# A change to a kernel

A Trainium2 kernel in Tile. Each change is traced through the code before it is run; then its result is given, and at the end why.

## The inputs

From the reference program:

~~~python
D_MODEL = 1024
BATCH = 1
SEQ = 512
DEPTH = 1
D_MIX = 2 * D_MODEL
D_CONV = D_MIX // 2
D_LRU = D_MIX - D_CONV
CONV_GROUPS = 8
LRU_HEADS = 8
LRU_HEAD_DIM = D_LRU // LRU_HEADS
CONV_KERNEL = 31
SHORT_CONV = 4
LRU_C = 8.0
D_IN = 3 * D_CONV + 2 * D_LRU
EPS = 1e-6
N_META = 16
GRID_W = 64
Q_BLOCK = 128
ROPE_THETA = 10000.0
MLA_HEADS = 4
Q_LORA = 256
KV_LORA = 128
NOPE_DIM = 128
ROPE_DIM = 64
V_DIM = 128
QK_DIM = NOPE_DIM + ROPE_DIM
GQA_HEADS = 4
GQA_KV_HEADS = 2
GQA_DIM = 128
AXIAL_HALF = GQA_DIM // 2
MLA_WIDTH = MLA_HEADS * V_DIM
GQA_WIDTH = GQA_HEADS * GQA_DIM
MIX_WIDTH = MLA_WIDTH + GQA_WIDTH
IN_SPLITS = (Q_LORA, KV_LORA, ROPE_DIM, GQA_HEADS * GQA_DIM, GQA_KV_HEADS * GQA_DIM, GQA_KV_HEADS * GQA_DIM)
IN_COLS = sum(IN_SPLITS)
IN_OFFSETS = tuple(int(o) for o in np.cumsum(IN_SPLITS)[:-1])
N_EXPERTS = 32
TOP_K = 4
D_FF = D_MODEL
SWIGLU_LIMIT = 7.0
SWIGLU_ALPHA = 1.702
RMS_EPS = 1e-6
LN_EPS = 1e-5
DEEPNORM_ALPHA = (2.0 * DEPTH) ** 0.25
def setup_inputs(seed=0):
    out = dict(first_inputs(seed))
    for name, value in second_inputs(seed + 1).items():
        if name != "x":
            out[name + "_2"] = value
    return out
def setup_inputs(seed=0):
    import zlib
    import numpy as np
    out = dict(_drawn_inputs(seed))
    spreads = {}
    factors = {'dw_b': 4.444,
     'cln_b': 6.888,
     'pw2_b': 3.803,
     'br': 8.0,
     'bi': 4.67,
     'g_q_a_2': 4.67,
     'g_q_gqa_2': 5.606,
     'g_k_gqa_2': 5.089,
     'b_router_2': 3.538,
     'b_gate_up_2': 8.0,
     'b_down_2': 6.41,
     'ln2_b_2': 2.853}
    for name, (base, spread) in spreads.items():
        noise = np.random.default_rng([zlib.crc32(name.encode()), seed]).standard_normal(out[name].shape)
        drawn = base * np.exp(spread * noise) if base else spread * noise
        out[name] = __import__('jax').numpy.asarray(drawn.astype(out[name].dtype))
    for name, factor in factors.items():
        out[name] = (out[name] * factor).astype(out[name].dtype)
    return out
~~~

## The kernel

This version passes the check below. Parts that the changes do not touch are left out, as marked.

~~~python
from contextlib import ExitStack
import numpy as np
import concourse.bass as bass
import concourse.tile as tile
from concourse import mybir
from concourse._compat import with_exitstack
F32 = mybir.dt.float32
F32R = mybir.dt.float32r
BF16 = mybir.dt.bfloat16
I32 = mybir.dt.int32
AF = mybir.ActivationFunctionType
OP = mybir.AluOpType
# ... lines 13 to 17 left out
NK = S + NM
HK = NK // 2
# ... lines 20 to 30 left out
STATIC = 1
PAIRS = (3, 9)
SMALL = (1, 2, 4, 6, 8, 10, 12, 14, 16, 18, 20, 22, 24, 26, 27, 28, 29, 30, 31)
TINY = (1, 4, 10)
DR_V, DR_LX, DR_G, DR_S, DR_0 = 8, 2, 1, 6, 3
def _tables():
# ... lines 37 to 56 left out
    sq[:, 2] = (p[:, None] < p[None, :])
    sq[:, 3] = p[None, :] + f(BIG)
    sq[:, 4, 0] = p
    sq[:, 4, 1:33] = np.arange(32)[None, :]
    sq[:, 4, 33:65] = (p[:, None] % 32 == np.arange(32)[None, :])
    sq[:, 4, 65] = p % 32
    sq[:, 4, 66:70] = (p[:, None] // 32 == np.arange(4)[None, :])
    assert NE - 1 in SMALL and NE - 1 not in TINY
    moe = np.zeros((128, 72 + NE), f)
# ... lines 66 to 72 stand in the diff
    moe[:, 66] = least[p % NE]
    moe[:, 67:67 + NE] = least
    moe[:64, 68 + NE] = moe[64:, 70 + NE] = 1.0
    return {"t_rope": np.ascontiguousarray(rope.astype(f)), "t_sq": sq, "t_moe": moe}
class Weights:
    def __init__(self, nc, pools, slots):
# ... lines 79 to 85 stand in the diff
    def ready(self):
        return self.raw and self.raw[0][-1] == self.used
    def issue(self):
        if not self.todo:
            return
        loads, split, n, pieces, at = self.todo.pop(0)
        pool, tag = slot = self.slots.pop(0)
        t = pool.tile([128, 2048], F32, tag=tag, name="wraw", bufs=1)
        for view, src in loads:
            self.nc.sync.dma_start(out=view(t), in_=src() if callable(src) else src)
        self.raw.append((t, split, n, pieces, slot, at))
        self.raw.sort(key=lambda r: r[-1])
    def prefetch(self):
        while self.slots and self.todo:
            self.issue()
    def split(self):
        t, s, n, pieces, slot, _ = self.raw.pop(0)
        self.used += 1
        if not s:
            self.part.append((t, slot))
            return
        raw = (t, slot)
        if s != "both":
            self.slots.append(slot)
        pool, tag = slot = self.parts.pop(0)
        self.parts.append(slot)
        hi = pool.tile([128, 2048], F32R, tag=tag + "h", name="whi", bufs=1)
        lo = pool.tile([128, 2048], F32R, tag=tag + "l", name="wlo", bufs=1)
        self.part.append((hi, lo, *raw) if s == "both" else (hi, lo))
        def piece(i):
            c = slice(n * i // pieces, n * (i + 1) // pieces)
            self.nc.scalar.copy(out=hi[:, c], in_=t[:, c])
            self.nc.vector.tensor_tensor(out=lo[:, c], in0=t[:, c], in1=hi[:, c].bitcast(F32), op=OP.subtract)
            if i == pieces - 1 and s != "both":
                self.issue()
# ... lines 121 to 128 stand in the diff
    def beyond(self, n):
        while self.ready() and len(self.part) < n:
            if self.raw[0][1] and sum(not isinstance(u[1], tuple) for u in self.part) > 1:
                break
            self.split()
    def get(self, ahead=1):
        self.ahead(1 + ahead)
        return self.part.pop(0)
@with_exitstack
def block_kernel(ctx, tc, A, out, dbg=None, upto=99):
# ... lines 139 to 151 left out
    def psa(name="pa", shape=(128, 512)):
        return ps[0].tile(list(shape), F32, tag="a", name=name, bufs=ps[1])
    def pss(name="pss"):
        return ps[0].tile([128, 2, 512], F32, tag="s", name=name, bufs=ps[2])
    def warm(n, r):
        o = psa("warm")
        for i in range(n):
            pe.matmul(o, r[:, 0:128], r[:, 0:512], start=True, stop=True)
    def mm3(o, l, r, first, last):
        (lh, ll), (rh, rl) = l, r
        pe.matmul(o, lh, rh, start=first, stop=False)
        pe.matmul(o, lh, rl, start=False, stop=False)
        pe.matmul(o, ll, rh, start=False, stop=last)
    def split(pl, src, shape, tag, bufs=None, hi_engine=None):
        hi = pl.tile(shape, F32R, tag=tag + "h", name=tag + "h", bufs=bufs)
        lo = pl.tile(shape, F32R, tag=tag + "l", name=tag + "l", bufs=bufs)
        split_to(hi, lo, src)
        return hi, lo
    def split_to(hi, lo, src):
        act.copy(out=hi, in_=src)
        dve.tensor_tensor(out=lo, in0=src, in1=hi.bitcast(F32), op=OP.subtract)
    def bcast(v, pl, tag, bufs=None):
        t = pl.tile([128, D], F32, tag=tag, name=tag, bufs=bufs)
# ... lines 175 to 177 left out
    W = Weights(nc, wp, [(wp, f"wraw{i}") for i in range(RAW)])
    def flat(t):
# ... lines 180 to 182 left out
    def kn(k, n):
        return lambda t: t[:, :k * n].rearrange("p (k n) -> p k n", k=k)
    mod_w, w_in, w_out = A["mod_w"][0], A["w_in"][0], A["w_out"][0]
    def add_cols(w, c0, n=256):
        W.add((kn(8, n), w[:, c0:c0 + n].rearrange("(k p) n -> p k n", p=128)), n=8 * n)
    for c in range(8):
        nh = 2 if c == 0 else 1
        W.add(*[(lambda t, q_=q_, a=a, m=8 // nh: k8(t)[:, m * a:m * a + m, 128 * q_:128 * q_ + 128],
                 w_in[1024 // nh * a:1024 // nh * (a + 1), 1024 * q_ + 128 * c:1024 * q_ + 128 * c + 128]
                 .rearrange("(k p) n -> p k n", p=128)) for a in range(nh) for q_ in range(2)], pieces=nh)
    def add_gates(i):
        W.add(*[(lambda t, q_=q_: t[:, 256 * q_:256 * q_ + 256].rearrange("p (h e) -> p h e", h=2),
                 A[w][0, 2 * i:2 * i + 2].rearrange("h p e -> p h e")) for q_, w in enumerate(("wr", "wi"))], split=False)
# ... lines 196 to 201 left out
    for i in range(4):
        add_cols(A["pw2_w"][0], 256 * i)
        W.add((kn(2, 1024), mod_w[256 * i:256 * i + 256, 2048:3072].rearrange("(k p) n -> p k n", p=128)), split=False)
    for i in range(8):
        W.add((kn(2, 1024), w_out[256 * i:256 * i + 256, :].rearrange("(k p) n -> p k n", p=128)))
# ... lines 207 to 219 left out
    W.add((kn(1, 1024), w_kvb.rearrange("(k p) n -> p k n", p=128)), n=1024)
    b_gu, b_dn = A["b_gate_up_2"][0], A["b_down_2"][0]
    for hf in range(2):
        for g in (1, 0):
            W.add((kn(4, 512), w_o[512 * g:512 * g + 512, 512 * hf:512 * hf + 512]
                   .rearrange("(k p) n -> p k n", p=128)))
        if hf == 0:
            W.add(*[(lambda t, q_=q_: t[32 * q_:32 * q_ + 32, 0:D].rearrange("e (g n) -> e g n", g=2),
                     b_gu.rearrange("e (g c n) -> e g c n", g=2, c=2)[:, :, q_ // 2, :]) for q_ in range(4)],
                  *[(lambda t, q_=q_: t[32 * q_:32 * q_ + 32, D:D + 512], b_dn[:, 512 * (q_ // 2):512 * (q_ // 2) + 512])
                    for q_ in range(4)], split=False)
# ... lines 231 to 237 stand in the diff
    PLACES = [(p, k) for p, its_ in enumerate(PASSES) for k in range(len(its_))]
    PASS_OF = [p for p, _ in PLACES]
    def units(b):
# ... lines 241 to 254 stand in the diff
            add_unit(p, dn, u, of)
    FIRST = lambda e: (w_gu[0], w_dn[0])
    for p, dn, u in units(0):
        add_unit(p, dn, u, FIRST)
    for u in range(4):
        add_unit(0, True, u, FIRST, 8)
    stA, pX, st = ExitStack(), ExitStack(), ExitStack()
    pB = st.enter_context(tc.tile_pool(name="pB", bufs=1))
# ... lines 263 to 272 left out
    for k in range(8):
# ... lines 274 to 277 left out
        mod_u.append(t)
# ... lines 279 to 283 left out
    def row_load(i, r0, src):
        t = R3 if i == 3 else R[:, i, :]
        pool.dma_start(out=t[r0:r0 + src.shape[0], :], in_=src)
# ... lines 287 to 293 left out
    W.prefetch()
# ... lines 295 to 308 left out
    def columns(i):
        pt = psa("ptr")
        pe.transpose(pt[:, 0:128], R3 if i == 3 else R[:, i, :], ident)
        act.copy(out=C[:, i, :], in_=pt[:, 0:128])
# ... lines 313 to 329 left out
    ptc = psa("ptc")
# ... lines 331 to 343 left out
    for k in range(8):
        pt = psa("ptx")
        for i in range(4):
            pe.transpose(pt[:, 128 * i:128 * i + 128], xt[i][:, 128 * k:128 * k + 128], ident)
        act.copy(out=nT[:, k, :], in_=pt)
    for i in range(3):
        columns(i)
    for q_ in range(4):
        mod_add(7, 512 * q_, 512 * q_ + 512)
    W.ahead(1)
    for hf in range(2):
        pm = pss("pm")
# ... lines 356 to 366 left out
    hl = pB.tile([128, 8, S], F32R, tag="hl", name="hl")
# ... lines 368 to 372 left out
    for k in range(8):
        split_to(hh[:, k, :], hl[:, k, :], nT[:, k, :])
# ... lines 375 to 383 left out
    pY = stY.enter_context(tc.tile_pool(name="pY", bufs=1, side="right"))
    pA = stA.enter_context(tc.tile_pool(name="pA", bufs=1))
# ... lines 386 to 417 left out
    acc = pY.tile([128, 8, NK], F32, tag="acc", name="acc")[:, :, 0:S]
# ... lines 419 to 426 left out
    VV = 13
# ... lines 428 to 432 left out
    def add_up(c):
        summed.append(c)
        if len(summed) == 2:
            pool.tensor_tensor(out=csum, in0=acc[:, summed[0], :], in1=acc[:, c, :], op=OP.add)
        elif len(summed) > 2:
            pool.tensor_tensor(out=csum, in0=csum, in1=acc[:, c, :], op=OP.add)
    def conv31(c):
        v, st_ = vt[c], {}
        np_ = 30 if c in POOL_CONV else POOL_TAPS.get(c, 0)
        def start():
            st_["o"] = acc[:, c, :] if np_ == 30 else pss("pc")[:, 0, :]
            act.activation(out=st_["o"], in_=v[:, 30:30 + S], func=AF.Identity, scale=dw_col(30, c),
                           bias=dw_b[:, c:c + 1])
        def tap(j):
            dve.scalar_tensor_tensor(out=acc[:, c, :] if j == 29 and not np_ else st_["o"], in0=v[:, j:j + S],
                                     scalar=dw_col(j, c), in1=st_["o"], op0=OP.mult, op1=OP.add)
        def pool_tap(j):
            pr_ = spare[1][:, 2 * S:3 * S].bitcast(F32) if j or np_ == 30 else acc[:, c, :]
# ... lines 451 to 512 left out
    def gate_weights():
        t, slot = W.get(0)
# ... lines 515 to 519 left out
    def lru_gates(p):
        wri = gw.pop(0)
        for c in (2 * p, 2 * p + 1):
# ... lines 523 to 525 left out
            ix = ixs[c] = vv("ixs")[:, 0:S]
# ... lines 527 to 548 left out
    def gate_acc(i):
        wg, slot = W.get(0)
# ... lines 551 to 600 left out
        for q_ in range(2):
# ... lines 602 to 613 left out
    cl = pB.tile([128, 8, S], F32R, tag="hl", name="cl")
    for c in range(8):
        split_to(ch[:, c, :], cl[:, c, :], acc[:, c, :])
    yc = pY.tile([128, 8, NK], F32, tag="acc", name="yc")[:, :, 0:S]
    def yparts(u):
        ys = []
        for n in (2 * u, 2 * u + 1):
            src = yc[:, n, :] if n < 8 else ylru[:, n - 8, :]
            ys.append([pA.tile([128, S + 32], F32R, tag="vv", name="yb", bufs=VV)[:, 0:S] for _ in range(2)])
# ... lines 623 to 656 left out
    x2 = pB.tile([128, 4, D], F32, tag="hl", name="x2")
# ... lines 658 to 660 left out
        for q_ in range(2):
# ... lines 662 to 701 left out
    for slot in extra:
# ... lines 703 to 706 left out
    hT = [pY.tile([128, 8, NK], F32R, tag=t, name=n) for t, n in (("acc", "hTh"), ("ylru", "hTl"))]
# ... lines 708 to 719 left out
        for q_ in range(2):
# ... lines 721 to 736 left out
    def h_T(i):
        for a in range(2):
            pt = psa("pth")
# ... lines 740 to 742 left out
    def meta_T():
        pt = psa("pthm")
# ... lines 745 to 772 left out
    scr = pB.tile([128, 8, S], F32, tag="hl", name="scr").rearrange("p a b -> p (a b)")
# ... lines 774 to 814 left out
        for q_ in range(2):
# ... lines 816 to 829 left out
    def normed(zc, c0):
        o = pss("pbc")
        for i in range(5):
            m = 128 if i < 4 else NM
            f0 = 128 * i
            while f0 < 128 * i + m:
                f1 = min(128 * i + m, HK if f0 < HK else NK)
                q_ = f0 // HK
# ... lines 838 to 945 left out
        live = []
# ... lines 947 to 979 left out
        for q_ in range(2):
            mm3(pk[:, q_, 0:HK], [t[:, 256 * hd:256 * hd + 128] for t in wkv],
                [t[:, HK * q_:HK * q_ + HK] for t in kvn[0]], True, True)
        kn_[hd] = [pG.tile([128, NK], F32R, tag=f"kgp{hd % 2}{t}", name="kn") for t in "hl"]
# ... lines 984 to 986 left out
    def scores(hd, i):
        if hd >= 4:
            parts, sc = [(qgp[hd - 4], kgp[(hd - 4) // 2], 0, 128)], hd - 2
        else:
            b0 = 64 * (hd % 2)
            parts, sc = [(qn_[hd], kn_[hd], 0, 128), (qr[hd // 2], kr[0], b0, b0 + 64)], 1
        s_ = pss("psc")
        for q_ in range(2):
# ... lines 995 to 1012 left out
    def probs_T(hd, kt):
        m = 128 if kt < 4 else NM
        pt = psa("ptp")
# ... lines 1016 to 1032 left out
            osp.extend(pB.tile([128, 8, S], F32R, tag=t, name=n) for t, n in (("hl", "osh"), ("hh", "osl")))
# ... lines 1034 to 1045 left out
    def g_first(pair):
        if pair == 0:
# ... lines 1048 to 1050 left out
            pPs.append(st1.enter_context(tc.tile_pool(name="pP", bufs=1, side="right")))
# ... lines 1052 to 1067 left out
    sums = psa("sums")
# ... lines 1069 to 1073 left out
    staggered(vgs[3:] + [g_ahead()] + latent + [steps[x] for x in "K0 K1 Q0 Q1 Q2 Q3 A0 A1 F0 F1 S0 V1 S1 V2 S2 S3".split()])
# ... lines 1075 to 1077 left out
    for s_, hd in enumerate(heads):
        for kt in range(5):
# ... lines 1080 to 1089 left out
            pend.append((hd, kt))
            if ended:
                weighed(ended.pop())
            if len(pend) > LAG:
                values(*pend[0])
                if pend.pop(0)[1] == 4:
                    ended.append(heads[s_ - (kt < LAG)])
# ... lines 1097 to 1104 left out
    def o_scales():
        pso = psa("pso")
# ... lines 1107 to 1116 left out
    pK = ctx.enter_context(tc.tile_pool(name="pK", bufs=1, side="right"))
# ... lines 1118 to 1127 left out
    W.parts.insert(0, (pK, "wpart2"))
    W.slots += [(pK, f"wraw{RAW + i}") for i in range(RAWK)]
    W.prefetch()
    l1b = bcast(A["ln1_b_2"], pC, "l1b")
    xg2 = [pK.tile([128, D], F32, name=f"xg{i}") for i in range(2)]
    moe = pK.tile([128, 72 + NE], F32, name="moe")
    sp.dma_start(out=moe, in_=A["t_moe"])
    bias_p = pK.tile([128, D + 512], F32R, name="bias_p")
    def biases():
        t, slot = W.get(0)
# ... lines 1138 to 1141 left out
        for r in (32, 96):
            dve.tensor_tensor(out=bias_p[r:r + 32], in0=t[r:r + 32], in1=bias_p[r:r + 32].bitcast(F32), op=OP.subtract)
        W.release(slot)
    def add_bias(o, se, g, b=bias_p):
        for c in range(2):
            r = slice(64 * c, 64 * c + 64)
            pe.matmul(o[c], se[r], b[r, 512 * g:512 * g + 512], start=True, stop=False)
# ... lines 1149 to 1151 left out
    selr = pK.tile([128, NE], F32R, name="selr")
    act.copy(out=selr, in_=sq5[:, 4, 33:65])
    aux = pK.tile([128, 5, 4, NE], BF16, name="aux")
    for i in range(4):
        dve.memset(aux[:, 0, i, :], 128.0 * i - S)
    dve.tensor_copy(out=aux[:, 1], in_=sq5[:, 4, 0:1].unsqueeze(2).to_broadcast([128, 4, NE]))
# ... lines 1158 to 1161 left out
    def router_terms():
        p_ = pss("prt")[:, 0, :]
        for k in range(8):
            pe.matmul(p_[:, 0:NE], l1bc[:, k:k + 1].to_broadcast([128, 128]), rw[:, k, :], start=(k == 0), stop=(k == 7))
        dve.tensor_tensor(out=rw, in0=rw, in1=l1gc.unsqueeze(2).to_broadcast([128, 8, NE]), op=OP.mult)
# ... lines 1167 to 1191 left out
    def logits_T(i):
        pt = pss("pth1")
        hT1[i] = xg2[i % 2].rearrange("p (k n) -> p k n", k=8)
        for a in range(2):
            for k in range(4):
                pe.transpose(pt[:, a, 128 * k:128 * k + 128], hr[:, i, 512 * a + 128 * k:512 * a + 128 * k + 128], ident)
        for a in range(2):
            act.copy(out=hT1[i][:, 4 * a:4 * a + 4, :], in_=pt[:, a, :].rearrange("p (k n) -> p k n", k=4))
    plg = {}
    def logits(i):
        plg[i] = psa("plog")
# ... lines 1203 to 1219 left out
    for hf in range(2):
# ... lines 1221 to 1223 left out
        for i in range(4):
            pa, pb = psa("pwa"), psa("pwb")
            for g, p_, w in ((1, pb, wb), (0, pa, wa)):
# ... lines 1227 to 1236 left out
            for g, p_ in ((1, pb), (0, pa)):
# ... lines 1238 to 1243 left out
                if i:
                    top4(i - 1)
                else:
                    W.ahead(1)
            elif i == 1:
                biases()
            elif i == 2:
                W.ahead(1)
# ... lines 1252 to 1257 stand in the diff
    top4(3)
    affine1(3)
    pp_ = psa("ppos")
    for i in range(4):
        for j in range(i + 1):
            pe.matmul(pp_[:, NE * i:NE * i + NE], trib[:, 0 if j == i else 1], sel[:, j, :], start=(j == 0), stop=(j == i))
    for j in range(4):
        pe.matmul(pp_[:, 4 * NE:5 * NE], trib[:, 1], sel[:, j, :], start=(j == 0), stop=(j == 3))
# ... lines 1266 to 1271 left out
    posb = pK.tile([128, 4, NE], F32, name="posb")
    dve.scalar_tensor_tensor(out=posb, in0=sel, scalar=BIG, in1=pp_[:, 0:4 * NE].rearrange("p (i e) -> p i e", i=4),
                             op0=OP.mult, op1=OP.add)
    gs = pC.tile([128, 4], F32, name="gs")
    gf = pK.tile([128, 4, NE], F32, name="gf")
    def gates():
# ... lines 1278 to 1280 left out
        dve.scalar_tensor_tensor(out=gf, in0=gate, scalar=1.0 / ALPHA,
                                 in1=gs.unsqueeze(2).to_broadcast([128, 4, NE]), op0=OP.mult, op1=OP.mult)
    iotab = sq5[:, 3, :]
    nsl = [0]
    def onehot(place, nt=1):
        oh = pK.tile([128, 4, 128], BF16, tag="oh", name="oh", bufs=2)
        if nt > 1:
            w = 128 // nt
            dims = [128, 4, nt, w]
            dve.tensor_tensor(out=oh.rearrange("p i (h n) -> p i h n", h=nt),
                              in0=iotab[:, 0:w].unsqueeze(1).unsqueeze(1).to_broadcast(dims),
                              in1=place.unsqueeze(3).to_broadcast(dims), op=OP.is_equal)
            return oh
        dve.tensor_tensor(out=oh, in0=iotab.unsqueeze(1).to_broadcast([128, 4, 128]),
                          in1=place.to_broadcast([128, 4, 128]), op=OP.is_equal)
        return oh
    def rows_at(oh, cols, c0=0, c1=5):
        pi_ = psa("pidx")
        for i in range(4):
            pe.matmul(pi_[:, c0:c1], oh[:, i, :], cols(i)[:, c0:c1], start=(i == 0), stop=(i == 3))
        pi2 = pK.tile([128, 5], F32, tag="pi2", name="pi2", bufs=4)
        dve.tensor_copy(out=pi2[:, c0:c1], in_=pi_[:, c0:c1])
        return pi2
    def rows_of(pi_, nt=1):
        ix = pK.tile([128, 1], I32, tag="ix", name="ix", bufs=6)
        to = pK.tile([128, 1], F32, tag="tok", name="tok", bufs=2) if nt > 1 else ix
        dve.scalar_tensor_tensor(out=to, in0=pi_[:, 0:1], scalar=float(S), in1=pi_[:, 1:2], op0=OP.add, op1=OP.add)
        back = ix
        if nt > 1:
            dve.tensor_copy(out=ix, in_=to)
            back = pK.tile([128, 1], I32, tag="back", name="back", bufs=6)
        w = 128 // nt
        xg = xg2[nsl[0] % 2][0:w]
        nsl[0] += 1
        pool.indirect_dma_start(out=xg, out_offset=None, in_=h1_d[:, :],
                                in_offset=bass.IndirectOffsetOnAxis(ap=ix[0:w], axis=0),
                                bounds_check=S - 1, oob_is_err=False)
        if nt > 1:
            j = 64 + (nt == 4)
            dve.tensor_scalar(out=back, in0=to, scalar1=float(nt), scalar2=moe[:, j:j + 1], op0=OP.mult, op1=OP.add)
        return back, xg
    def gates_of(pi_):
# ... lines 1323 to 1330 stand in the diff
    Pk = pK.tile([128, NE], F32, name="Pk")
    pcol = pK.tile([128, 2], F32, name="pcol")
    ky = lrep.rearrange("p i e -> p (i e)")
    key, gtr, kc = ky[:, 0:NE], ky[:, NE:2 * NE], ky[:, 2 * NE:2 * NE + 1]
    dve.tensor_copy(out=cnt, in_=pp_[:, 4 * NE:5 * NE])
    dve.tensor_copy(out=pcol[:, 1:2], in_=pp_[:, 5 * NE:5 * NE + 1])
    dve.scalar_tensor_tensor(out=key, in0=cnt, scalar=float(NE), in1=moe[:, 67:67 + NE], op0=OP.mult, op1=OP.subtract)
    dve.scalar_tensor_tensor(out=kc, in0=pcol[:, 1:2], scalar=float(NE), in1=moe[:, 66:67], op0=OP.mult,
                             op1=OP.subtract)
    dve.tensor_scalar(out=gtr, in0=key, scalar1=kc, scalar2=None, op0=OP.is_gt)
    dve.tensor_reduce(out=pcol[:, 0:1], in_=gtr, axis=mybir.AxisListType.X, op=OP.add)
    dve.tensor_scalar(out=Pk, in0=moe[:, 0:NE], scalar1=pcol[:, 0:1], scalar2=None, op0=OP.is_equal)
    pp1 = psa("pperm")
    pe.matmul(pp1[:, 0:NE], sq5[0:NE, 4, 65:66].to_broadcast([NE, 128]), Pk[0:NE], start=True, stop=True)
    pe.matmul(pp1[:, NE:2 * NE], pcol[0:NE, 1:2].to_broadcast([NE, 128]), Pk[0:NE], start=True, stop=True)
# ... lines 1346 to 1352 left out
    dump("posb", posb)
# ... lines 1354 to 1359 left out
    pM = stM.enter_context(tc.tile_pool(name="pM2", bufs=1))
    SIG7 = float(1.0 / (1.0 + np.exp(-1.702 * 7.0)))
    def pick(onehot_e, kt):
# ... lines 1363 to 1368 left out
        dve.tensor_tensor(out=t, in0=posb, in1=onehot_e.unsqueeze(1).to_broadcast([128, 4, NE]), op=OP.mult)
        dve.tensor_reduce(out=pl2, in_=t, axis=mybir.AxisListType.X, op=OP.add)
        dve.tensor_scalar(out=pl2, in0=pl2, scalar1=kt, scalar2=None, op0=OP.subtract)
        dve.tensor_tensor(out=tb, in0=aux.rearrange("p c i e -> p (c i) e"),
                          in1=onehot_e.unsqueeze(1).to_broadcast([128, 20, NE]), op=OP.mult)
        dve.tensor_reduce(out=cf, in_=tb, axis=mybir.AxisListType.X, op=OP.add)
        dve.tensor_copy(out=cx.rearrange("p c i -> p (c i)"), in_=cf)
        return pl2.unsqueeze(2), lambda i: cx[:, :, i]
    def transposed_rows(xg):
        w = xg.shape[0]
        pt = psa("pxt")
        for k in range(8):
            pe.transpose(pt[:, w * k:w * k + w], xg[:, 128 * k:128 * k + 128], ident[0:w, 0:w])
        return pt[:, 0:8 * w].rearrange("p (k n) -> p k n", k=8)
    def transposed(xg, a, pt):
        for k in range(4):
            pe.transpose(pt[:, 128 * k:128 * k + 128], xg[:, 512 * a + 128 * k:512 * a + 128 * k + 128], ident)
        return slice(4 * a, 4 * a + 4), pt.rearrange("p (k n) -> p k n", k=4)
    def swiglu(pg, ac, a=2):
# ... lines 1388 to 1394 left out
        dve.scalar_tensor_tensor(out=ac.rearrange("p (a n) -> p a n", a=a), in0=sg, scalar=SIG7, in1=lp,
                                 op0=OP.min, op1=OP.mult)
    def scatter(y, ix, nt=1):
        dst = acc_d[:, :] if nt == 1 else acc_d[:, :].rearrange("s (h n) -> (s h) n", h=nt)
        pool.indirect_dma_start(out=dst, out_offset=bass.IndirectOffsetOnAxis(ap=ix, axis=0),
                                in_=y, in_offset=None, bounds_check=nt * S - 1, oob_is_err=False, compute_op=OP.add)
    def act_T(ac, c, k=2, pairs=True):
        pt = psa("pat")
        for j in range(k):
            c0 = 128 * k * c
            src = ac[:, c0 + j:c0 + 256:2] if pairs else ac[:, c0 + 128 * j:c0 + 128 * j + 128]
            pe.transpose(pt[:, 128 * j:128 * j + 128], src, ident)
        return pt[:, 0:128 * k].rearrange("p (k n) -> p k n", k=k)
    def into(parts, k, src):
        split_to(*[t[:, k, :] for t in parts], src)
    def order():
        wk = pM.tile([128, 1024], F32, tag="y", name="wk")
        Pb, pT = wk[:, 288:416], wk[:, 512:768]
        pt = pss("pord")[:, 0, :]
        pe.transpose(pt[:, 0:128], posb.rearrange("p i e -> p (i e)"), ident)
        pe.transpose(pt[:, 128:256], gf.rearrange("p i e -> p (i e)"), ident)
        yield
        act.copy(out=pT, in_=pt[:, 0:256])
        dve.tensor_tensor(out=Pb.rearrange("p (i e) -> p i e", i=4), in0=Pk.unsqueeze(1).to_broadcast([128, 4, NE]),
                          in1=sq5[:, 4, 66:70].unsqueeze(2).to_broadcast([128, 4, NE]), op=OP.mult)
        dve.tensor_copy(out=selr, in_=Pk)
        yield
        pp2 = psa("pperm")
        for j in range(2):
            pe.matmul(pp2[:, 128 + 128 * j:256 + 128 * j], pT[:, 128 * j:128 * j + 128], Pb, start=True, stop=True)
        dve.tensor_copy(out=posb.rearrange("p i e -> p (i e)"), in_=pp2[:, 128:256])
        pg = pp2[:, 256:384].rearrange("p (i e) -> p i e", i=4)
        dve.tensor_copy(out=aux[:, 2], in_=pg)
        dve.tensor_tensor(out=gf, in0=pg, in1=aux[:, 2], op=OP.subtract)
        dve.tensor_copy(out=aux[:, 3], in_=gf)
        dve.tensor_tensor(out=gf, in0=gf, in1=aux[:, 3], op=OP.subtract)
        dve.tensor_copy(out=aux[:, 4], in_=gf)
# ... lines 1432 to 1436 left out
    def further():
        one = ones[:, 0:NE]
        xy = pM.tile([128, 256], F32, tag="yt", name="xy")
        xw, xrow = [xy[:, 128 * i:128 * i + n * NX].rearrange("p (k n) -> p k n", k=n) for i, n in enumerate((4, 3))]
        nx, inc, off, rest = xw[:, 0], xw[:, 1], xw[:, 2], xw[:, 3]
        dve.tensor_tensor(out=rest, in0=cnt, in1=moe[:, NE:2 * NE], op=OP.subtract)
# ... lines 1443 to 1446 left out
        dve.tensor_tensor(out=off, in0=inc, in1=nx, op=OP.subtract)
        yield
        xi = pM.tile([128, 2, NX, NE], BF16, tag="xi", name="xi")
        kk_ = sq5[:, 4, 1:1 + NX].unsqueeze(2).to_broadcast([128, NX, NE])
        def ebc(a):
            return a.unsqueeze(1).to_broadcast([128, NX, NE])
# ... lines 1453 to 1469 left out
        dve.scalar_tensor_tensor(out=off, in0=off, scalar=128.0, in1=moe[:, NE:2 * NE], op0=OP.mult, op1=OP.subtract)
# ... lines 1471 to 1474 left out
        dve.scalar_tensor_tensor(out=xs4[:, 3], in0=sq5[:, 4, 1:1 + NX], scalar=128.0, in1=xs4[:, 2], op0=OP.mult,
                                 op1=OP.subtract)
        dve.tensor_scalar(out=xs4[:, 3], in0=xs4[:, 3], scalar1=-8 * 128.0, scalar2=None, op0=OP.add)
        dve.tensor_tensor(out=xs4[:, 3], in0=xs4[:, 3], in1=xs4[:, 0], op=OP.mult)
        dve.tensor_scalar(out=xs4[:, 3], in0=xs4[:, 3], scalar1=8 * 128.0, scalar2=None, op0=OP.add)
        yield
        dve.tensor_copy(out=xt_i[:, 0:NX], in_=xrow[0:1, 2])
        dve.tensor_copy(out=xt_i[:, NX:NX + 1], in_=inc[0:1, NE - 1:NE])
        dve.tensor_copy(out=xrow[:, 0], in_=xs4[:, 1])
        dve.tensor_copy(out=xrow[:, 1], in_=xs4[:, 3])
        pool.dma_start(out=x_d, in_=xrow)
        pool.dma_start(out=xi_d, in_=xt_i[:, 0:NX])
    its = {}
# ... lines 1488 to 1494 stand in the diff
        if k:
            pl2 = pM.tile([128, 4], F32, tag="pl2", name="pl2", bufs=2)
            dve.tensor_scalar(out=pl2, in0=posb[:, :, p], scalar1=128.0, scalar2=None, op0=OP.subtract)
            pl = pl2.unsqueeze(2)
        its[n] = {"oh": onehot(pl, small(n) or 1), "cols": lambda i: aux[:, :, i, p], "se": selr[:, p:p + 1].to_broadcast([128, 128]),
                  "acc": {}, "ac": {}, "pa": {}, "parts": {}}
    def selectors(n):
        se, p, m = pM.tile([128, 160], F32R, tag="se", name="se", bufs=2), PASS_OF[n], moe[:, 67 + NE:72 + NE]
        m, w = (m[:, 1:4:2], 64) if small(n) == 2 else (m, 32)
        k = m.shape[1]
        dve.tensor_scalar(out=se[:, 0:k * w].rearrange("p (k w) -> p k w", k=k), in0=m.unsqueeze(2).to_broadcast([128, k, w]),
                          scalar1=Pk[:, p:p + 1], scalar2=None, op0=OP.mult)
        its[n]["se"] = [se[:, 0:128]] if k == 2 else [se[:, 32:160], se[:, 0:128]]
    def fetch(n):
        it = its[n]
        it["pi"] = rows_at(it["oh"], it["cols"], 0, 5)
    def gather(n):
        it = its[n]
        it["ix"], it["xg"] = rows_of(it["pi"], small(n) or 1)
        if n == NI - 1:
            it["tk"] = pK.tile([128, 4], F32, name="tk")
            for i in range(4):
                dve.scalar_tensor_tensor(out=it["tk"][:, i:i + 1], in0=it["pi"][:, 0:1], scalar=S - 128 * i + BIG,
                                         in1=it["pi"][:, 1:2], op0=OP.add, op1=OP.add)
        it["gt"] = gates_of(it["pi"])
    def late_gates(n):
        it = its[n]
        it["gt"] = gates_of(rows_at(it["oh"], it["cols"], 2, 5))
    def xpose(n):
        it = its[n]
# ... lines 1525 to 1532 stand in the diff
        it = its[n]
        if small(n):
            xp = pM.tile([128, 8, 128 // small(n)], F32, tag="xTh" if small(n) == 2 else "xTs", name="xTs")
            act.copy(out=xp, in_=it["pt"])
            for g in range(2):
                for k in range(8):
                    it["parts"][g, k] = xp[:, k]
            return
        xp = x_tile()
        for pt in it["pt"]:
            into(xp, *pt)
        for g in range(2):
            for k in range(8):
                it["parts"][g, k] = [t[:, k, :] for t in xp]
    def glu(n, g):
        it = its[n]
        if small(n):
            n_ = 1024 // small(n)
            tag = "ac" if PLACES[n][1] == 0 else "acs"
            it["ac"][0] = pM.tile([128, n_], F32, tag=tag, name="ac", bufs=2 - PLACES[n][1])
            swiglu(it["acc"][0], it["ac"][0], 2)
            return
        it["ac"][g] = pM.tile([128, 512], F32, tag="ac", name="ac", bufs=2)
        swiglu(it["acc"][g], it["ac"][g])
    def at_T(n, c):
        it = its[n]
        if small(n) and c % 2:
            return
        if small(n):
            it["pa"][c] = act_T(it["ac"][0], c // 2, 4 // small(n), paired(PASS_OF[n]))
        else:
            it["pa"][c] = act_T(it["ac"][c // 2], c % 2, 2, paired(PASS_OF[n]))
    def at_parts(n, c):
        it = its[n]
        if small(n):
            if c == 0:
                if n == NI - 1:
                    it["at"] = pM.tile([128, 8, 128], F32, tag="xTl", name="ats")[:, 0:4]
                elif PLACES[n][1]:
                    it["at"] = pM.tile([128, 2, 128], F32, tag="ats", name="ats")
                else:
                    it["at"] = pM.tile([128, 4, 128], F32, tag="ath", name="ats")
            if c % 2 == 0:
                k, w = 4 // small(n), 128 // small(n)
                k0 = c // 2 * k
                act.copy(out=it["at"][:, k0:k0 + k, :], in_=it["pa"].pop(c))
                for r in range(4):
                    it["parts"][2, 2 * c + r] = it["at"][:, k0 + r % k, w * (r // k):w * (r // k) + w]
            return
        if c == 0:
            it["at"] = [pM.tile([128, 8, 128], F32R, tag=t, name=t) for t in ("ath", "atl")]
        at, to = it["at"], 2 * c
        into(at, slice(to, to + 2), it["pa"].pop(c))
        for j in range(2):
            it["parts"][2, 2 * c + j] = [t[:, to + j, :] for t in at]
    def finish(n):
        it = its.pop(n)
        y = pM.tile([128, 256], F32, tag="yt", name="y") if PLACES[n][1] else pM.tile([128, D], F32, tag="y", name="y")
        if small(n):
            c = slice(0, 1024 // small(n))
            act.activation(out=y[:, c], in_=it["acc"][2][:, 0], func=AF.Copy, scale=it["gt"])
            scatter(y[:, c], it["ix"], small(n))
            return
        act.activation(out=y.rearrange("p (a n) -> p a n", a=2), in_=it["acc"][2], func=AF.Copy, scale=it["gt"])
        scatter(y, it["ix"])
    def small_products(n, dn, u, w, half):
        it, (t, slot), nt = its[n], w[-2:], small(n)
        w_, n_ = 128 // nt, 1024 // nt
        if u == 0:
            a = pss("pg")[:, :, 0:n_]
            it["acc"][2 if dn else 0] = a
        a = it["acc"][2 if dn else 0]
        def cols(g):
            return [a[w_ * c:w_ * c + w_, 0 if dn else g, :] for c in range(nt)]
        if u == 0:
            for g in ((2,) if dn else (0, 1)):
                for j, se in enumerate(it["se"]):
                    pe.matmul(a[:, 0 if dn else g, :], se, bias_p[:, 512 * g + n_ * j:512 * g + n_ * j + n_],
                              start=j == 0, stop=False)
        for k in range(2):
            l = it["parts"][2, 2 * u + k] if dn else it["parts"][0, u]
            for c, o in enumerate(cols(k)):
                c0 = 1024 * k + n_ * c
# ... lines 1616 to 1622 stand in the diff
            return small_products(n, dn, u, w, half)
        wh, wl = w[:2]
        if u == 0:
            for g in ((2,) if dn else (0, 1)):
                it["acc"][g] = pss("pg")
                add_bias([it["acc"][g][:, c, :] for c in range(2)], it["se"], g)
        if not dn:
            sh, sl_ = it["parts"][0, u]
            for j, (l, r) in enumerate(((sh, wh), (sl_, wh), (sh, wl))):
                for c in range(4):
                    pe.matmul(it["acc"][c // 2][:, c % 2, :], l, r[:, 512 * c:512 * c + 512], start=False,
# ... lines 1634 to 1637 left out
        for k in range(2):
            sh, sl_ = it["parts"][2, 2 * u + k]
            last = u == 3 and k == 1
            for l, r, end in ((sh, wh, False), (sh, wl, False), (sl_, wh, last)):
                for c in range(2):
                    c0 = 1024 * k + 512 * c
                    pe.matmul(it["acc"][2][:, c, :], l, r[:, c0:c0 + 512], start=False, stop=end)
            if k == 0:
                half()
    def beside(b):
        before, midst = {j: [] for j in range(13)}, {j: [] for j in range(13)}
        this = PASSES[b] if b < NE else []
        last = PASSES[b - 1] if b else []
        for n in reversed(last):
            for c in range(4):
                midst[(0, 0, 2, 2)[c]].append((at_T, n, c))
                before[(1, 1, 3, 3)[c]].append((at_parts, n, c))
        if b == NE - 1:
            n = NI - 1
            midst[9] += [(at_T, n, c) for c in (0, 2)]
            before[10] += [(at_parts, n, c) for c in (0, 2)]
        if b == NE:
            midst, before = [{j: [] for j in range(13)} for _ in range(2)]
        if b > 1:
            before[0] += [(finish, n) for n in PASSES[b - 2]]
        for j, ns in ((6 if b < NE else 8, last), (10 if b else 7, PASSES[b + 1] if b + 1 < NE else [])):
            before[j] += [(selectors, n) for n in ns if small(n)]
        for n in reversed(this):
            before[8].append((glu, n, 0))
            if not small(n):
# ... lines 1668 to 1679 stand in the diff
                    before[2 + j].append((place, n))
                    midst[2 + j].append((fetch, n))
                if b == 1:
                    midst[1].append((fetch, n))
                before[4 + j].append((gather, n))
                midst[9 + j].append((xpose, n))
                before[10 + j].append((xparts, n))
            if b + 2 < NE:
                n = PASSES[b + 2][0]
                before[10].append((place, n))
                midst[11].append((fetch, n))
        return before, midst
# ... lines 1692 to 1696 left out
    def of(e, known={}):
        if e < STATIC:
# ... lines 1699 to 1702 left out
    def further_tiles():
        at_slot, slots = W.slots[0], W.slots[1:]
        total = nc.values_load(xt_i[0:1, NX:NX + 1], min_val=0, max_val=NX)
        msch.close()
        with tc.For_i(0, total, 1) as it:
            with tc.manual_schedule():
# ... lines 1709 to 1715 left out
                dn = w_dn[bass.ds(er, 1)].rearrange("a k n -> (a k) n")
# ... lines 1717 to 1719 left out
                pi_ = rows_at(onehot(place_), cols_)
                (ix, xg), gt = rows_of(pi_), gates_of(pi_)
                oer = pM.tile([128, 1], F32, tag="oel", name="oel")
                dve.tensor_scalar(out=oer, in0=sq5[:, 4, 65:66], scalar1=xr[:, 2:3], scalar2=None, op0=OP.is_equal)
                se = oer.to_broadcast([128, 128])
                xT = pM.tile([128, 8, 128], F32R, tag="xTh", name="xTf").bitcast(F32)
                for a in range(2):
                    k, src_ = transposed(xg, a, psa("pxt"))
# ... lines 1728 to 1731 left out
                for g, (w, src) in enumerate(((gu[:, 0:D], xT), (gu[:, D:], xT), (dn, aT))):
                    p_ = [psa("pg") for _ in range(2)]
                    add_bias(p_, se, g, bias_p.bitcast(F32))
                    for q_ in range(4):
                        wpool, tag = slots[nl % len(slots)]
                        nl += 1
                        t = wpool.tile([128, 2, 1024], F32, tag=tag, name="wl", bufs=1)
                        sp.dma_start(out=t, in_=rows2(w[256 * q_:256 * q_ + 256, :], g == 2))
                        for k in range(2):
                            for c in range(2):
                                pe.matmul(p_[c], src[:, 2 * q_ + k, :], t[:, k, 512 * c:512 * c + 512],
                                          start=False, stop=(q_ == 3 and k == 1))
                    if g < 2:
                        ac = pM.tile([128, 512], F32, tag="ac", name="ac", bufs=2)
                        for c in range(2):
                            swiglu(p_[c].unsqueeze(1), ac[:, 256 * c:256 * c + 256], 1)
                        for c in range(2):
                            act.copy(out=aT[:, 4 * g + 2 * c:4 * g + 2 * c + 2, :], in_=act_T(ac, c))
                    else:
                        for c in range(2):
                            act.activation(out=y[:, 512 * c:512 * c + 512], in_=p_[c], func=AF.Copy, scale=gt)
                scatter(y, ix)
# ... lines 1754 to 1761 stand in the diff
    for b in range(2, NE + 1):
        add_block(b, of)
    ordering, lists = order(), further()
# ... lines 1765 to 1772 stand in the diff
            j += 8 * (b == NE)
            last = b == NE and u == 3
            if last:
                keep = [slot for slot in W.slots if slot[0] is not pM][:4]
                for slot in keep:
                    W.slots.remove(slot)
                oT = keep[1][0].tile([128, 16, 128], F32R, tag=keep[1][1], name="oT", bufs=1)
                for i in range(4):
                    dve.tensor_scalar(out=oT[:, i, :], in0=iotab, scalar1=its[NI - 1]["tk"][:, i:i + 1], scalar2=None,
# ... lines 1782 to 1787 left out
                for k, v in enumerate((A["ln2_g_2"], A["ln2_b_2"])):
                    sp.dma_start(out=l2[:, k, :], in_=bass.AP(tensor=v.tensor, offset=v.offset, ap=[[0, 128], [1, D]]))
            run(before[j])
            if b == NE and u == 0:
                run([(finish, n) for n in PASSES[NE - 2]])
            if last:
# ... lines 1794 to 1798 left out
            if len(PASSES[p]) > 1:
                n0, n1 = PASSES[p]
                products(n0, dn, u, w, lambda: None)
                run(midst[j])
                products(n1, dn, u, w, lambda: None)
            else:
                products(PASSES[p][0], dn, u, w, lambda: run(midst[j]))
# ... lines 1806 to 1813 left out
        if b == 0:
            run(before[8])
    it = its.pop(NI - 1)
    ys = [t.rearrange("p a n -> p (a n)")[:, 0:512] for t in x_tile()]
    act.activation(out=ys[0], in_=it["acc"][2][:, 0, :], func=AF.Copy, scale=it["gt"])
    dve.scalar_tensor_tensor(out=ys[1], in0=it["acc"][2][:, 0, :], scalar=it["gt"], in1=ys[0].bitcast(F32),
                             op0=OP.mult, op1=OP.subtract)
    sums_, late_ = [], []
    for i in range(4):
        if i == 1:
            o = [psa("po") for c in range(2)]
        else:
            t = pss("po")
# ... lines 1827 to 1833 left out
        sums_.append(o)
    for i in range(4):
        mv = pK.tile([128, 4], F32, name=f"mv{i}")
# ... lines 1837 to 1845 left out
        for c in range(2):
# ... lines 1847 to 1852 left out
            else:
                dve.scalar_tensor_tensor(out=t, in0=sums_[i][c], scalar=mean, in1=g, op0=OP.subtract, op1=OP.mult)
                dve.scalar_tensor_tensor(out=t, in0=t, scalar=rstd, in1=b, op0=OP.mult, op1=OP.add)
            late_.append((out[0, 128 * i:128 * i + 128, sl_], t))
# ... lines 1857 to 1868 left out
def kernel(**inputs):
# ... lines 1870 to 1877 left out
    outs = [nc.dram_tensor(f"out_{i}", s, mybir.dt.from_np(np.dtype(d)), kind="ExternalOutput").ap()
            for i, (s, d) in enumerate(_OUTS)]
# ... lines 1880 to 1883 left out
~~~

## The check

Each version is built for the chip and then run in the instruction-level simulator with its race detector on. The run must end, and the outputs must be finite and agree with the reference within bounds. A version can fail by a data race, a semaphore race, a deadlock, NaN or inf, wrong values, a read of memory that it has not written, or a refusal by the build. The simulator fills memory that was never written with NaN and refuses most reads of bytes that still belong to an earlier tile. Tile gives a tile its slot at its first write; tiles of one tag take their slots in the order in which the code first writes them, while other ready work may be reordered; a deadlock over slots is found when the kernel is built. The race detector takes semaphore waits and drains, with what follows from them, as order. Queue order serves between TensorE's matmuls and transposes, except in the row-tile case below; on another engine it does not order a compute instruction's write after an earlier compute instruction's read, whatever the distance. It also counts as data races, when nothing orders them, two engines on one PSUM bank and 32-partition quadrant, reads included; two matmuls from different row tiles of one tiling mode into one bank and quadrant; and two Pool instructions in which different Q7 cores both read or both write the same 16 partitions, the cores being counted from each operand's start partition. A wait on an engine's compute instruction covers its earlier compute instructions. Most reads of SBUF or PSUM bytes last written under another tensor's name are refused, padding included.

## Change 1, to the kernel above

~~~diff
--- before.py
+++ after.py
@@ -66,7 +66,7 @@
     large = [q_ for q_ in range(STATIC, NE) if q_ not in PAIRS and q_ not in SMALL]
     for r, q_ in enumerate([*PAIRS, *large, *[q_ for q_ in SMALL if q_ not in TINY], *TINY, *range(STATIC)]):
         moe[:, q_] = r
-        moe[:, 32 + q_] = 160 if q_ in PAIRS else 32 if q_ in TINY else 64 if q_ in SMALL else 128
+        moe[:, 32 + q_] = 160 if q_ in PAIRS else 32 if q_ in TINY else 64 if q_ in SMALL else 96 if q_ < STATIC else 128
     moe[:, 64] = p // 64
     moe[:, 65] = p // 32
     least = np.arange(NE) + 131072.0 * (np.arange(NE) < STATIC)
@@ -79,7 +79,7 @@
         self.nc, self.slots = nc, list(slots)
         self.parts = [(pools, f"wpart{i}") for i in range(2)]
         self.todo, self.raw, self.part = [], [], []
-        self.last, self.used = 0, 0
+        self.last, self.used, self.lent = 0, 0, []
     def add(self, *loads, split=True, n=2048, pieces=1, late=0):
         self.todo.append((loads, split, n, pieces, self.last + late))
         self.last += 1
@@ -121,8 +121,13 @@
         piece(0)
         self.rest = [lambda i=i: piece(i) for i in range(1, pieces)]
     def release(self, slot):
-        self.slots.append(slot)
-        self.issue()
+        if slot not in self.lent:
+            self.slots.append(slot)
+            self.issue()
+    def lend(self):
+        self.lent = [(pool, tag + x) for pool, tag in self.parts for x in "hl"]
+        self.slots += self.lent
+        self.prefetch()
     def ahead(self, n):
         while len(self.part) < n and self.ready():
             self.split()
@@ -231,7 +236,7 @@
     w_gu, w_dn = A["w_gate_up_2"][0], A["w_down_2"][0]
     PASSES, ni = [], 0
     for p in range(NE):
-        k = 1 + (p in PAIRS)
+        k = 1 + (p in PAIRS or p < STATIC)
         PASSES.append(list(range(ni, ni + k)))
         ni += k
     NI = ni
@@ -241,14 +246,14 @@
         return ([(b, False, u) for u in range(8)] if b < NE else []) + \
             ([(b - 1, True, u) for u in range(4)] if b else [])
     def paired(p):
-        return p not in PAIRS and p not in TINY
+        return p not in PAIRS and p not in TINY and p >= STATIC
     def rows2(w, pairs):
         return w.rearrange("(p k) n -> p k n" if pairs else "(k p) n -> p k n", p=128)
     def add_unit(p, dn, u, of, late=0):
         def src():
             w = of(p)[dn]
             return rows2(w[256 * u:256 * u + 256, :], paired(p)) if dn else w[128 * u:128 * u + 128, :]
-        W.add((kn(2, 1024) if dn else flat, src), split="both" if p in PAIRS else p not in SMALL,
+        W.add((kn(2, 1024) if dn else flat, src), split="both" if p in PAIRS else p not in SMALL and p >= STATIC,
               late=late)
     def add_block(b, of):
         for p, dn, u in units(b):
@@ -1252,6 +1257,7 @@
                 next(terms)
             elif i == 3:
                 next(terms)
+    W.lend()
     logits_T(3)
     norm1(3)
     logits(3)
@@ -1323,8 +1329,14 @@
         gt = pK.tile([128, 1], F32, tag="gt", name="gt", bufs=6)
         dve.scalar_tensor_tensor(out=gt, in0=pi_[:, 2:3], scalar=pi_[:, 3:4], in1=pi_[:, 4:5], op0=OP.add, op1=OP.add)
         return gt
-    oh_ = onehot(posb[:, :, 0:1])
-    first = rows_of(rows_at(oh_, lambda i: aux[:, :, i, 0], 0, 2))
+    first = []
+    for nt, p0 in ((2, 0), (4, 64)):
+        pl = posb[:, :, 0:1]
+        if p0:
+            pl = pK.tile([128, 4], F32, name="pl1").unsqueeze(2)
+            dve.tensor_scalar(out=pl, in0=posb[:, :, 0:1], scalar1=float(p0), scalar2=None, op0=OP.subtract)
+        oh_ = onehot(pl, nt)
+        first.append((oh_, *rows_of(rows_at(oh_, lambda i: aux[:, :, i, 0], 0, 2), nt)))
     cnt = pK.tile([128, NE], F32, name="cnt")
     pmr = pK.tile([128, NE], F32, name="pmr")
     pm_i = pK.tile([1, NE], I32, name="pm_i")
@@ -1488,7 +1500,7 @@
     def small(n):
         if PASS_OF[n] in TINY or PLACES[n][1]:
             return 4
-        return 2 if PASS_OF[n] in SMALL else 0
+        return 2 if PASS_OF[n] in SMALL or PASS_OF[n] < STATIC else 0
     def place(n):
         p, k = PLACES[n]
         pl = posb[:, :, p:p + 1]
@@ -1525,8 +1537,7 @@
         if small(n):
             it["pt"] = transposed_rows(it["xg"])
         else:
-            pt = pss("pxt") if n == 0 else None
-            it["pt"] = [transposed(it["xg"], a, pt[:, a, :] if n == 0 else psa("pxt")) for a in range(2)]
+            it["pt"] = [transposed(it["xg"], a, psa("pxt")) for a in range(2)]
     def x_tile():
         return [pM.tile([128, 8, 128], F32R, tag=t, name=t) for t in ("xTh", "xTl")]
     def xparts(n):
@@ -1616,7 +1627,8 @@
                 pe.matmul(o, l, t[:, c0:c0 + n_], start=False, stop=u == 3 and k == 1 if dn else u == 7)
             if k == 0:
                 half()
-        W.release(slot)
+        if n == PASSES[PASS_OF[n]][-1]:
+            W.release(slot)
     def products(n, dn, u, w, half):
         it = its[n]
         if small(n):
@@ -1668,12 +1680,14 @@
                 before[9 if b else 8].append((glu, n, 1))
         nxt = PASSES[b + 1] if b + 1 < NE else []
         if b == 0:
-            before[4].append((place, 1))
-            midst[4].append((fetch, 1))
-            before[5] += [(gather, 1), (late_gates, 0)]
-            before[8].append((place, 2))
-            midst[7].append((xpose, 1))
-            before[8].append((xparts, 1))
+            n1, n2 = PASSES[1][0], PASSES[2][0]
+            before[4].append((place, n1))
+            midst[4].append((fetch, n1))
+            before[5].append((gather, n1))
+            before[3] += [(late_gates, 0), (late_gates, 1)]
+            before[8].append((place, n2))
+            midst[7].append((xpose, n1))
+            before[8].append((xparts, n1))
         else:
             for j, n in enumerate(nxt):
                 if j:
@@ -1754,8 +1768,10 @@
         msch.enter_context(tc.manual_schedule())
     W.slots += [(pM, f"wraw{RAW + RAWK + i}") for i in range(RAWX)]
     W.prefetch()
-    its[0] = {"oh": oh_, "cols": lambda i: aux[:, :, i, 0], "ix": first[0], "xg": first[1],
-              "se": selr[:, 0:1].to_broadcast([128, 128]), "acc": {}, "ac": {}, "pa": {}, "parts": {}}
+    for n, (oh_, ix, xg) in enumerate(first):
+        its[n] = {"oh": oh_, "cols": lambda i: aux[:, :, i, 0], "ix": ix, "xg": xg, "acc": {}, "ac": {}, "pa": {},
+                  "parts": {}}
+        selectors(n)
     for p, dn, u in units(1):
         if not dn:
             add_unit(p, dn, u, of, -4)
@@ -1765,8 +1781,9 @@
     next(ordering)
     W.ahead(3)
     warm(12, bias_p)
-    xpose(0)
-    xparts(0)
+    for n in PASSES[0]:
+        xpose(n)
+        xparts(n)
     for b in range(NE + 1):
         before, midst = beside(b)
         for j, (p, dn, u) in enumerate(units(b)):
~~~

### Trace

1. The diff, hunk by hunk.
 - `_tables`: position 0 gets capacity 96 in `moe[:, 32 + q_]`.
 - `Weights`: adds `lent`. `release` drops a lent slot, and `lend` offers the tags `wpart*h` and `wpart*l` as raw slots.
 - `PASSES`: position 0 gets two tiles, n = 0 and 1. `paired(0)` becomes False and its weights are unsplit.
 - `W.lend()` comes after the `w_o` loop.
 - `first`: two one-hots (nt 2 at offset 0, nt 4 at offset 64), with a new tile `pl1`.
 - `small`, `xpose`: tile 0 is small, so the `pss` branch goes.
 - `small_products`: only the last tile of a pass releases.
 - `beside`, b = 0: indices renamed, `late_gates` moved to `before[3]`.
 - Start-up: `its[0]` and `its[1]` built with `selectors`, then transposed in a loop.

2. Tile numbering. PASSES[0]=[0,1], PASSES[1]=[2], PASSES[2]=[3], PASSES[3]=[4,5]. `small(0)` is 2 (64 rows) and `small(1)` is 4 (32 rows) through `PLACES[1][1]`. 64 + 32 = 96, the table's capacity. `further` subtracts `moe[:, NE:2 * NE]`, so the overflow starts at 96. Counts agree.

3. One-hots. For nt = 2, w = 64, `place.unsqueeze(3)` is [128,4,1,1], broadcast to [128,4,2,64]. `pl1` unsqueezed is [128,4,1], the shape of `posb[:, :, 0:1]`; the `tensor_scalar` writes all of it before `onehot` reads it. Both operands are fp32 in SBUF on VectorE. `rows_at(..., 0, 2)` reads `aux[:, 0]` and `aux[:, 1]`, written earlier.

4. Could the gathers leave unwritten rows in `xg`? They go to `xg2[0][0:64]` and `xg2[1][0:32]`. `hT1[i] = xg2[i % 2]` was filled whole by the copies in `logits_T`, under the same tile, so rows skipped by `bounds_check` hold finite numbers. Their scatter index is at least nt·S, out of bounds, so they add nothing.

5. Down-projection order for tile 0. `small_products` puts columns 1024k + 512c at partition half c, bank k. `swiglu` halves each bank to 256, so `ac` column 256g + j in half c is feature 512g + 256c + j, if gate and up alternate; its first lines are left out. `act_T` unpaired takes chunks of 128, and `parts[2, 2c+r]` is `at[:, k0 + r % 2, 64 * (r // 2):...]`: for c = 0, keys 0 to 3 are features 0, 128, 256, 384. Unit u reads keys 2u and 2u+1 against rows 256u + 128k, which `rows2(..., False)` gives. Tile 1 has k = 1 and 32-wide pieces, also in steps of 128. The two tiles share unpaired weights consistently.

6. PSUM. Tiles 0 and 1 each open one `pss` for gate/up, where a PAIRS pass opens three. Each bank's bias matmul starts over all 128 partitions; later matmuls have K = 128 and differ only in column position, so no row tiles meet. Both transposes fit one `psa`: 8·64 = 512 and 8·32 = 256.

7. `oh` has two buffers, now both held until `late_gates`. Does the third wait on a later reader? `place(2)` is at `before[4]`, and both readers at `before[3]`, earlier in code. This closes.

8. Does `late_gates` at `before[3]` read `aux[:, 2:5]` unwritten? `order()` writes them in its third segment, the one that also writes the permuted `posb`. `place(2)` at `before[4]` reads permuted `posb`, so that segment runs no later than trip j = 3. Whether it precedes `run(before[3])` is set by the `next` calls in left-out lines; two segments remained when j = 0 began, so one per trip would finish at j = 1. Not shown as a fault.

9. `se`, two buffers. Tiles 0 and 1 take both, read at u = 0 of b = 0. `before[7]` makes tile 2's; at b = 1 `before[6]` remakes 0 and 1 for the down units at j = 8; tile 3's comes at `before[10]`. Each earlier reader precedes in code. `Pk` and `moe` are written before the first `selectors`, and `Pk[:, 0]` names expert 0, whose rank is fixed by `least`.

10. Shared tags. `xTs` holds tile 1 until j = 7; tile 2's `xparts` sits in `before[8]`, after. `acs` and `ats` go to tile 1. `yt`: `finish(1)` runs at b = 2 `before[0]`, while `xy` of `further()` uses `yt` too, with the pool's one buffer. If the generator were still running then, `y` would wait on later `xy` work. Its `next` calls are left out; formerly the first `yt` finish was for position 3 at b = 5. Open, not shown to fail.

11. Lent slots. Six tags, tile [128, 2048] fp32, equal in bytes to `whi` and `wlo`, and written whole by `flat` or `kn(2, 1024)`. All `w_o` matmuls precede `lend` in code, so the slots free normally. Could a lent raw tile be split, so that `hi` wants its own slot? After lending, position 0 (12 units), positions 1 and 2 are all unsplit; the first split is position 3's, behind 32 units. Lent slots stand ahead of `RAWX` slots and of anything released later, and are used once, so they take position 0 or early position 1 units, as far as RAW and RAWK (left out) allow.

12. Could a later `hi` write, for position 3, block on a lent tile not yet read? Position 0's down units are consumed before position 2's. Position 3's loads need many earlier releases to reach a slot. Nothing shown lets the split overtake.

13. Release. Tile 0 skips it, tile 1 does it after its last matmul. For PAIRS, `w[-2:]` is the raw pair and tile 5 is last, so it releases once. Single-tile passes release as before. A lent release issues nothing, but each remaining raw slot still issues the next load, so the queue order holds.

14. Remaining buffers. `ix`, `back` and `gt` have six; by `finish(0)` and `finish(1)` at b = 2 only tiles 0 to 3 have drawn. `tok` has two, read at once within `rows_of`.

15. Weighing. No printed line shows a failure. The riskiest new accesses are the earlier reads of `aux[:, 2:5]`, supported by `place` needing the same `order` segment by `before[4]`, and the earlier `yt` tile, whose partner's timing is unseen. The lent slots close on positions 0 to 2 being unsplit. The forecast is a pass, with a deadlock over `yt` or the lent tags as the main doubt.

Verdict before the run: it passes the check (chance of passing: 66 in 100).

### Result

The version passed the check. It also gave the right result on a Trainium2 chip.

## Why change 1 passed

A near version deadlocked:

~~~text
DeadlockException: Deadlock detected!
Tile oh_5947 (needed by I-5948, InstTensorTensor from kernel.py::1296) is waiting for a slot of tag 'oh' (without tag= or offset=, a tile's tag is its name) of pool 'pK' (bufs=2); all of that tag's slots are held by oh_5747, oh_5767.
Tile wraw_6170 (needed by I-6171, InstDMACopy from kernel.py::95) is waiting for a slot of tag 'wraw7' of pool 'pK' (bufs=1); all of that tag's slots are held by wraw_5227.
If the tiles on a line above must be live at the same time, raise bufs= for their tag or give some of them another tag.
  line 1898, in kernel: with tile.TileContext(nc) as tc:
~~~

From that version to this one:

~~~diff
--- before.py
+++ after.py
@@ -1685,6 +1685,5 @@
             midst[4].append((fetch, n1))
             before[5].append((gather, n1))
-            before[6].append((late_gates, 0))
-            before[7].append((late_gates, 1))
+            before[3] += [(late_gates, 0), (late_gates, 1)]
             before[8].append((place, n2))
             midst[7].append((xpose, n1))
~~~

The tightest place is the tag `oh`, `bufs=2`. The loop over `((2, 0), (4, 64))` makes two one-hots and keeps both in `its[0]["oh"]` and `its[1]["oh"]`, because `late_gates` reads them again through `rows_at(it["oh"], it["cols"], 2, 5)`. The third tile of the tag is written by `place(n1)`, put in `before[4]`. The line that keeps this right is `before[3] += [(late_gates, 0), (late_gates, 1)]`: both last readers come earlier in code than the third tile's first write, so both slots can be freed for it.

The near version put the readers in `before[6]` and `before[7]`. Its message says that `oh_5947` waits on tag `oh` of pool `pK`, held by `oh_5747` and `oh_5767`: the one-hots of tiles 0 and 1, still owed to readers that stand later in code. The load of `wraw_6170`, waiting for `wraw7`, is likely a consequence, since the stalled program never reaches the release of `wraw_5227`.

The rule, from the check's text and the message: a tile takes its slot at its first write, in code order within a tag, and the slot is freed only after the earlier tile's last reader.

The trace in hindsight. Step 7 decided it: two held, third at `before[4]`, "both readers at `before[3]`, earlier in code".

Step 15 puts its doubt on other places than the one step 7 had closed: it names the `aux[:, 2:5]` reads and "a deadlock over `yt` or the lent tags as the main doubt", while the near version's deadlock was over `oh`.

Steps 8 and 10 rested on left-out `next` calls; step 8's "one per trip" was a guess. Step 5 left the first lines of `swiglu` open, and steps 11 and 12 left the RAW counts open. The pass settles these doubts for the simulator, and the correct chip result supports the values there; the exact timing of `order()` and `further()` remains unseen.

To carry over. When a change keeps one more tile of a tag alive under `tc.manual_schedule()`, as here, count the tag's `bufs` and check that every held tile's last reader stands in the code before the first write of the tile that needs its slot, or at least does not wait behind that write.
